# Gated convolution and mLSTM mixer block followed by routed top-two experts

A Trainium2 kernel in raw Bass, and a series of changes to it. Each change is traced through the code, then its result is given.

The kernel runs 640 tokens in five tiles of 128 through a gated convolution branch, mLSTM chains and an output projection, then normalises them into `h2` and routes each token to two of 16 experts. Sync loads weights through the three-part ring `raw`, act, dve and Pool split operands into high and low parts, and PE multiplies them into PSUM. The expert phase works on blocks of 128 rows, two per pair, with `pairs` read at run time: Pool gathers tokens into `xg`, act and dve evacuate results into the two slots of `yy`, and `store_y` sends each slot to `y_d`. `h2_out` earlier fills the overflow blocks of `y_d` with rows of `h2`, so that every row holds data before Pool gathers two rows per token into `ya` and `yb`. Hand-placed semaphores order the engines and the DMAs; `y_st[s]` counts completed DMAs into `y_d`, 16 for each: the stores of slot `s` and the fills with `n % 2 == s`.

## The inputs

The reference program's inputs, by name, type and shape:

~~~text
x_prompt: float32 [1, 128, 1024]
x_sample: float32 [1, 512, 1024]
state_C: float32 [1, 1, 2, 4, 128, 128]
state_n: float32 [1, 1, 2, 4, 128]
state_m: float32 [1, 1, 2, 4]
c: float32 [1, 1024]
c_ctx: float32 [1024]
norm1_g: float32 [1, 1024]
w_ada: float32 [1, 1024, 6144]
b_ada: float32 [1, 6144]
w_in: float32 [1, 1024, 5136]
b_in: float32 [1, 5136]
b_gates: float32 [1, 2, 2, 4]
w_dw: float32 [1, 31, 512]
b_dw: float32 [1, 512]
conv_ln_g: float32 [1, 512]
conv_ln_b: float32 [1, 512]
w_conv_out: float32 [1, 512, 1024]
mlstm_hn_g: float32 [1, 512]
w_mlstm_out: float32 [1, 512, 1024]
w_o: float32 [1, 1024, 1024]
norm2_g: float32 [1, 1024]
w_rg: float32 [1, 1024, 4]
b_rg: float32 [1, 4]
w_re: float32 [1, 1024, 16]
b_re: float32 [1, 16]
w_e_gate: float32 [1, 16, 1024, 256]
w_e_up: float32 [1, 16, 1024, 256]
w_e_down: float32 [1, 16, 256, 1024]
norm_final_g: float32 [1024]
~~~

## The kernel

This version passes the check below. Parts that the changes do not touch are left out, as marked.

~~~python
from contextlib import ExitStack
import concourse.bass as bass
from concourse import mybir
P = 128
D = 1024
KT = D // P
TP, TL = 128, 512
T = TP + TL
NT = T // P
HALF = T // 2
H, HD = 4, 128
DI = H * HD
CT = DI // P
CK = 31
PADW = CK // 2
GW = 64
ROWS = TL // GW
PITCH = GW + PADW
U0 = PADW
U1 = PADW + TP + PADW
UW = U1 + ROWS * PITCH
YW = UW - 2 * PADW
NE, GE, NG = 16, 4, 4
DE = 256
CAP = P
OVER = 9
NB = NE + OVER
NS = NB + NB % 2
FILL = (NS - NE) // 2
CH = 2048
NRAW = 3
EPS = 1e-6
QS = HD ** -0.5
NEG = -1e30
F32, F32R, BF16, I32 = mybir.dt.float32, mybir.dt.float32r, mybir.dt.bfloat16, mybir.dt.int32
ALU = mybir.AluOpType
ACT = mybir.ActivationFunctionType
AX = mybir.AxisListType.X
MUL, ADD, SUB, MAX, MIN = ALU.mult, ALU.add, ALU.subtract, ALU.max, ALU.min
V_CTX, V_C, V_G1, V_BSH, V_BSC, V_BA, V_BGA, V_BQ, V_BK, V_BV, V_BO, V_BMA, V_BMB, V_BDW, V_LG, V_LB, V_HN, NV = (
    0, 8, 16, 24, 32, 40, 44, 48, 52, 56, 60, 64, 72, 80, 84, 88, 92, 96)
C_A, C_GA, C_Q, C_K, C_V, C_O, C_IF = 0, 512, 1024, 1536, 2048, 2560, 3072
C_MA, C_MB = C_IF + 16, C_IF + 16 + D
def units():
    u = [("ada", n) for n in range(8)]
    ada = iter(range(8, 24))
    def z(kind, n, with_ada=True):
        for i in range(n):
            u.append((kind, i))
            if with_ada and kind not in ("gmb",) or (with_ada and i < 2):
                k = next(ada, None)
                if k is not None:
                    u.append(("ada", k))
    for i in range(2):
        u.append(("ga", i))
        u.append(("a", i))
        u.append(("ada", next(ada)))
    for kind, n in (("v", 2), ("k", 2), ("q", 2), ("gma", 4), ("o", 2)):
        z(kind, n)
    for i in range(4):
# ... lines 61 to 67 left out
UNITS = units()
G0 = len(UNITS)
WCOL = {"a": C_A, "ga": C_GA, "q": C_Q, "k": C_K, "v": C_V, "o": C_O, "gma": C_MA, "gmb": C_MB}
ZKINDS = tuple(WCOL)
# ... lines 72 to 84 left out
TILES, TILES_OF = psum_tiles()
TILE_AT = {m: n for n, m in enumerate(TILES)}
UNIT_AT = {m: n for n, m in enumerate(UNITS)}
def chunk_order(first):
    return [0, 1, 2, 3, 4] if first == 0 else [0, 4, 3, 2, 1]
def build(nc, a, out):
    top = ExitStack()
    block_stack = ExitStack()
    def sem(name):
        return top.enter_context(nc.semaphore(name))
    def keep(name, shape, dt=F32):
        return top.enter_context(nc.sbuf_tensor(name, shape, dt))
    mod_d = nc.dram_tensor("mod_d", [4, 4 * D], F32, kind="Internal").ap()
    h2_d = nc.dram_tensor("h2_d", [T, D], F32, kind="Internal").ap()
    y_d = nc.dram_tensor("y_d", [NS * CAP, D], F32, kind="Internal").ap()
# ... lines 100 to 121 left out
    K = 1024
    spans = []
    def place(name, at, shape, dt=F32):
        with ExitStack() as s:
            if at:
                s.enter_context(nc.sbuf_tensor(f"gap_{name}", [P, int(at)], mybir.dt.uint8))
            t = s.enter_context(nc.sbuf_tensor(name, shape, dt))
        return t
# ... lines 130 to 194 left out
    row_i = place("row_i", R0 + 3 * K + 64, [P, NT, 2], I32)
    slot_i = place("slot_i", R0 + 3 * K + 128, [P, NS], I32)
    expert_i = place("expert_i", R0 + 4 * K + 640, [P, NS], I32)
    pairs_i = place("pairs_i", R0 + 4 * K + 768, [P, 1], I32)
    sel5 = place("sel5", R0 + 3 * K + 320, [5, 2, P])
    h2t = place("h2t", 40 * K, [P, 2, KT, P])
    r1 = place("r1", 48 * K, [P, 20, NT * NE])
    oa = place("oa", 56 * K, [P, 2, NT, P], BF16)
    ob = place("ob", 59 * K, [P, 2, NT, 2, NS], BF16)
    obh = place("obh", 62 * K, [P, NT, NS])
    orow = place("orow", 64 * K, [P, NS - NE, NE])
    picks = place("picks", 65 * K, [P, NT, NE], BF16)
    h2 = place("h2", 20 * K, [P, NT, D])
    scol = place("scol", R0 + 4 * K + 512, [5, 2])
    tokcol = place("tokcol", R0 + 4 * K + 576, [P, 1])
# ... lines 210 to 230 left out
    psum = top.enter_context(nc.psum_tensor("psum", [P, 8, 512], F32))
# ... lines 232 to 254 left out
    gsum_done = sem("gsum_done")
    gate_abs, gate_ln, gate_max = sem("gate_abs"), sem("gate_ln"), sem("gate_max")
    gate_rows, gate_pe, gate_tables = sem("gate_rows"), sem("gate_pe"), sem("gate_tables")
    r_done = sem("r_done")
    st_done, st_free = sem("st_done"), sem("st_free")
    w_done = sem("w_done")
    p_done = sem("p_done")
    mm_done = sem("mm_done")
    t_done = sem("t_done")
    num_done = sem("num_done")
    cout_st, m_st = sem("cout_st"), sem("m_st")
    hn_inv, hn_rstd, hn_scaled, hn_pe, hmt_done = (
        sem(n) for n in ("hn_inv", "hn_rstd", "hn_scaled", "hn_pe", "hmt_done"))
    o_done = sem("o_done")
    conv_step, ln_pe, ln_cent, ln_sq, ln_inv, ln_rstd, ln_norm, ln_y = (
        sem(n) for n in ("conv_step", "ln_pe", "ln_cent", "ln_sq", "ln_inv", "ln_rstd", "ln_norm", "ln_y"))
    sga_done = sem("sga_done")
    b_hi, b_lo = sem("b_hi"), sem("b_lo")
    ab_done, ab_free = sem("ab_done"), sem("ab_free")
    m_sum, m_hi, m_lo = sem("m_sum"), sem("m_hi"), sem("m_lo")
    gb_in = [sem(f"gb_in{i}") for i in range(2)]
    gb_pe, gb_free, gb_dve = sem("gb_pe"), sem("gb_free"), sem("gb_dve")
    bsc_done = sem("bsc_done")
    x2_in, x2_done = sem("x2_in"), sem("x2_done")
    wo_done, wo_free = sem("wo_done"), sem("wo_free")
    h2_ss, h2_inv, h2_rstd, h2_dve, h2_pe, h2_ev, lg_done, lg_free = (
        sem(n) for n in ("h2_ss", "h2_inv", "h2_rstd", "h2_dve", "h2_pe", "h2_ev", "lg_done", "lg_free"))
    h2_st = sem("h2_st")
    rt_x, rt_exp, rt_pe = sem("rt_x"), sem("rt_exp"), sem("rt_pe")
    picked, hots, tables = sem("picked"), sem("hots"), sem("tables")
    e_hi, e_lo, d_hi, d_lo, e_used = (sem(n) for n in ("e_hi", "e_lo", "d_hi", "d_lo", "e_used"))
    slot_set = sem("slot_set")
    xg_in = [sem(f"xg_in{i}") for i in range(2)]
    xt_done, x_hi, x_lo = sem("xt_done"), sem("x_hi"), sem("x_lo")
    gu_done, sil_done, act_done, at_done, a_hi, a_lo, dn_done = (
        sem(n) for n in ("gu_done", "sil_done", "act_done", "at_done", "a_hi", "a_lo", "dn_done"))
    y_act, y_dve = sem("y_act"), sem("y_dve")
    y_st = [sem(f"y_st{i}") for i in range(2)]
    yg_in = [sem(f"yg_in{i}") for i in range(NT)]
    f_scaled, f_both, f_gated, f_sum, f_ss, f_inv, f_rstd, f_out = (
        sem(n) for n in ("f_scaled", "f_both", "f_gated", "f_sum", "f_ss", "f_inv", "f_rstd", "f_out"))
    f_st = sem("f_st")
    VROWS = [(V_CTX, a["c_ctx"]), (V_C, a["c"][0]), (V_G1, a["norm1_g"][0]),
             (V_BSH, a["b_ada"][0, 0:2 * D]), (V_BA, a["b_in"][0, C_A:C_Q]), (V_BQ, a["b_in"][0, C_Q:C_IF]),
             (V_BMA, a["b_in"][0, C_MA:C_MB + D]), (V_BDW, a["b_dw"][0]), (V_LG, a["conv_ln_g"][0]),
             (V_LB, a["conv_ln_b"][0]), (V_HN, a["mlstm_hn_g"][0])]
    def wsrc(kind, i):
        if kind == "ada":
            return a["w_ada"][0, :, i * 256:(i + 1) * 256].rearrange("(k p) n -> p k n", p=P)
        if kind in WCOL:
            c = WCOL[kind] + i * 256
            return a["w_in"][0, :, c:c + 256].rearrange("(k p) n -> p k n", p=P)
        if kind in ("wc", "wm"):
            w = a["w_conv_out" if kind == "wc" else "w_mlstm_out"]
            return w[0, :, i * 512:(i + 1) * 512].rearrange("(k p) n -> p k n", p=P)
        return a["w_o"][0, :, i * 256:(i + 1) * 256].rearrange("(k p) n -> p k n", p=P)
    def chunk(t, slot, rows):
        return t[:, slot, :].rearrange("p (k n) -> p k n", k=rows)
    def lat(plane, width):
        return conv[:, plane, width:width + ROWS * PITCH].rearrange("p (r w) -> p r w", w=PITCH)[:, :, 0:GW]
    def accp(c):
        return 4 if c == 0 else c - 1
    CHAINS = [(h, d) for h in range(H) for d in range(2)]
    hooks = {}
    def raw_owner(g):
        return (g - G0) % 3
    def raw_landed(eng, g):
        eng.wait_ge(raw_in[g % NRAW], 16 * (g // NRAW + 1))
    VEC_IN = 16 * (len(VROWS) + 1)
    GATE_IN = 16 * 8 + 32
    def chunk_used(eng, g):
        kind, i = UNITS[g]
        if TILES_OF[g]:
            eng.wait_ge(z_done, TILES_OF[g][-1][0] + 1)
        elif kind in ("wc", "wm"):
            eng.wait_ge(ab_done, 8 * (i + 1))
        else:
            eng.wait_ge(wo_done, NT * (i + 1))
    def split_matmuls(pe, dst, pairs):
        n = 3 * len(pairs)
        k = 0
        for lh, ll, rh, rl in pairs:
            for left, right in ((lh, rh), (lh, rl), (ll, rh)):
                mm = pe.matmul(dst, left, right, start=(k == 0), stop=(k == n - 1))
                k += 1
        return mm
    def load_mod(eng, j):
        if j >= 2:
            eng.wait_ge(gb_pe, 4 * (j - 1))
        eng.dma_start(mk[0:4, j % 2, :], mod_d[:, j * D:(j + 1) * D]).then_inc(gb_in[j % 2], 16)
        eng.dma_start(mk[4:5, j % 2, :], a["b_ada"][0:1, (j + 2) * D:(j + 3) * D]).then_inc(gb_in[j % 2], 16)
    def h2_out(act, t):
        act.wait_ge(h2_dve, t + 1)
        act.dma_start(h2_d[t * P:(t + 1) * P, :], h2[:, t, :]).then_inc(h2_st, 16)
        for n in range(t, NS - NE, NT):
            act.dma_start(y_d[(NE + n) * CAP:(NE + n + 1) * CAP, :], h2[:, t, :]).then_inc(y_st[n % 2], 16)
        if t >= 2:
            act.wait_ge(lg_done, t - 1)
        for q in range(2):
            act.wait_ge(h2_pe, 2 * t + q + 1)
            act.activation(h2t[:, t % 2, 4 * q:4 * q + 4, :],
                           psum[:, (2 * t + q) % 4, :].rearrange("p (k n) -> p k n", k=4), ACT.Copy).then_inc(h2_ev, 1)
    def routing(dve, then):
        four = lambda n: r1[:, n, 0:80].rearrange("p (t g e) -> p t g e", t=NT, g=NG)
        full = lambda n: r1[:, n, 0:80].rearrange("p (t e) -> p t e", t=NT)
        col = lambda n: r1[:, n, 0:NT]
        over = lambda ap, w: ap.unsqueeze(2).to_broadcast([P, NT, w])
        desc = r1[:, 19, 0:NG]
        then(dve.tensor_scalar(desc, iota[:, 0:NG], -1.0, float(NG), MUL, ADD))
        def first_max(src, top, hot, t1, t2):
            then(dve.tensor_reduce(top, src, AX, MAX))
            then(dve.tensor_tensor(t1, src, over(top, NG), ALU.is_ge))
            then(dve.tensor_tensor(t1, t1, desc.unsqueeze(1).to_broadcast([P, NT, NG]), MUL))
            then(dve.tensor_reduce(t2, t1, AX, MAX))
            then(dve.tensor_tensor(hot, t1, over(t2, NG), ALU.is_equal))
        gl, el = lg[:, :, 0:NG], lg[:, :, NG:20].rearrange("p t (g e) -> p t g e", g=NG)
        first_max(gl, col(2), plane(3, NG), plane(4, NG), col(5))
        dve.tensor_tensor(rexp[0], gl, over(col(2), NG), SUB).then_inc(rt_x, 1)
        then(dve.tensor_tensor(four(6), el, plane(3, NG).unsqueeze(3).to_broadcast([P, NT, NG, GE]), MUL))
        then(dve.tensor_reduce(plane(7, GE), four(6).rearrange("p t g e -> p t e g"), AX, ADD))
        first_max(plane(7, GE), col(8), plane(9, GE), plane(4, GE), col(5))
        then(dve.scalar_tensor_tensor(out=plane(10, GE), in0=plane(9, GE), scalar=NEG, in1=plane(7, GE), op0=MUL, op1=ADD))
        first_max(plane(10, GE), col(11), plane(12, GE), plane(4, GE), col(5))
        dve.tensor_tensor(r1[:, 1, 0:NT], col(11), col(8), SUB).then_inc(rt_x, 1)
        for n, hot in ((13, 9), (14, 12)):
            then(dve.tensor_tensor(four(n), plane(3, NG).unsqueeze(3).to_broadcast([P, NT, NG, GE]),
                                   plane(hot, GE).unsqueeze(2).to_broadcast([P, NT, NG, GE]), MUL))
# ... lines 382 to 389 left out
        dve.wait_ge(rt_pe, 1)
        pos, q, cnt, ov, incl, base, blk, s = full(2), full(6), r1[:, 7, 0:NE], r1[:, 8, 0:NE], r1[:, 9, 0:NE], r1[:, 10, 0:NE], full(11), full(12)
        then(dve.tensor_copy(pos, psum[:, 5, 0:NT * NE].rearrange("p (t e) -> p t e", t=NT)))
        then(dve.tensor_copy(cnt, psum[:, 5, NT * NE:(NT + 1) * NE]))
        then(dve.tensor_scalar(q, pos, float(CAP), None, ALU.is_ge))
        then(dve.tensor_scalar(ov, cnt, float(CAP), None, ALU.is_gt))
        for k in range(2, -(-T // CAP)):
            then(dve.scalar_tensor_tensor(out=q, in0=pos, scalar=float(k * CAP), in1=q, op0=ALU.is_ge, op1=ADD))
            then(dve.scalar_tensor_tensor(out=ov, in0=cnt, scalar=float(k * CAP), in1=ov, op0=ALU.is_gt, op1=ADD))
        then(dve.tensor_tensor_scan(incl, ones[:, 0:NE], ov, 0.0, MUL, ADD))
        then(dve.tensor_tensor(base, incl, ov, SUB))
        then(dve.scalar_tensor_tensor(out=base, in0=base, scalar=float(NE - 1), in1=iota[:, 0:NE], op0=ADD, op1=SUB))
        wide = lambda ap: ap.unsqueeze(1).to_broadcast([P, NT, NE])
        then(dve.tensor_tensor(blk, q, wide(base), ADD))
        then(dve.tensor_scalar(full(15), q, 0.0, None, ALU.is_gt))
        then(dve.tensor_tensor(blk, blk, full(15), MUL))
        then(dve.tensor_tensor(blk, blk, wide(iota[:, 0:NE]), ADD))
        then(dve.scalar_tensor_tensor(out=s, in0=q, scalar=-float(CAP), in1=pos, op0=MUL, op1=ADD))
        for i, hot in enumerate((13, 14)):
            then(dve.tensor_tensor(full(15), full(hot), blk, MUL))
            then(dve.tensor_reduce(col(16), full(15), AX, ADD))
            then(dve.tensor_tensor(full(15), full(hot), s, MUL))
            then(dve.tensor_reduce(col(17), full(15), AX, ADD))
            then(dve.scalar_tensor_tensor(out=col(18), in0=col(16), scalar=float(CAP), in1=col(17), op0=MUL, op1=ADD))
            then(dve.tensor_copy(row_i[:, :, i], col(18)))
            then(dve.tensor_tensor(oa[:, i, :, :], iota[:, :].unsqueeze(1).to_broadcast([P, NT, P]), over(col(17), P),
                                   ALU.is_equal))
            then(dve.tensor_tensor(obh[:, :, :], iota[:, 0:NS].unsqueeze(1).to_broadcast([P, NT, NS]), over(col(16), NS),
                                   ALU.is_equal))
            then(dve.tensor_scalar(ob[:, i, :, 0, :], obh[:, :, :], tokcol[:, :], None, MUL))
            ins = dve.tensor_tensor(ob[:, i, :, 1, :], obh[:, :, :], over(iota[:, 0:NT], NS), MUL)
            if i == 0:
                then(ins)
        ins.then_inc(hots, 1)
        dve.wait_ge(hots, 1)
        over_e = r1[:, 17, 0:NS - NE]
        then(dve.tensor_tensor(orow[:, :, :], iota[:, 0:NS - NE].unsqueeze(2).to_broadcast([P, NS - NE, NE]),
                               incl.unsqueeze(1).to_broadcast([P, NS - NE, NE]), ALU.is_ge))
        then(dve.tensor_reduce(over_e, orow[:, :, :], AX, ADD))
        then(dve.tensor_scalar(over_e, over_e, float(NE - 1), None, MIN))
        dve.tensor_copy(expert_i[:, 0:NE], iota[:, 0:NE])
        dve.tensor_copy(expert_i[:, NE:NS], over_e)
        odds, pairs = r1[:, 18, 0:(NS - NE) // 2], r1[:, 18, 8:9]
        then(dve.tensor_scalar(odds, iota[:, 0:NS - NE:2], incl[:, NE - 1:NE], None, ALU.is_lt))
        then(dve.tensor_reduce(pairs, odds, AX, ADD))
        dve.tensor_copy(pairs_i[:, :], pairs)
        dve.wait_ge(rt_pe, 2)
        then(dve.tensor_copy(r1[:, 16, 0:2 * NS], psum[:, 6, 0:2 * NS]))
        then(dve.scalar_tensor_tensor(out=r1[:, 17, 0:NS], in0=r1[:, 16, NS:2 * NS], scalar=float(P), in1=r1[:, 16, 0:NS],
                                      op0=MUL, op1=ADD))
        dve.tensor_copy(slot_i[:, :], r1[:, 17, 0:NS]).then_inc(tables, 1)
    def pair_count(eng):
        eng.wait_ge(tables, 1)
        return eng.value_load(pairs_i[0:1, 0:1], min_val=0, max_val=(NS - NE) // 2) + NE // 2
    def over_pairs(eng, pairs, body):
        body(0, True, False)
        with eng.Fori(1, pairs - 1) as j:
            body(j, False, False)
        body(pairs - 1, False, True)
    def experts_pool(pool):
        pool.wait_ge(h2_st, 16 * NT)
        pairs = pair_count(pool)
        def carry(n, ap):
            pool.tensor_tensor(tick[:, n:n + 1], ap, ap, ADD)
        def gather(j, s, count):
            pool.tensor_copy(slot_b[:, s:s + 1], slot_i[:, bass.ds(count, 1)]).then_inc(slot_set, 1)
            pool.wait_ge(slot_set, count + 1)
            carry(0, slot_b[:, s:s + 1])
            pool.indirect_dma_start(out=xg[:, s, :], out_offset=None, in_=h2_d,
                                    in_offset=bass.IndirectOffsetOnAxis(ap=slot_b[:, s:s + 1], axis=0),
                                    bounds_check=T - 1).then_inc(xg_in[s], 16)
        def body(j, first, last):
            for s in range(2):
                b = 2 * j + s
                if not last:
                    pool.wait_ge(xt_done, 2 * b + 2)
                    carry(1, slot_i[:, 0:1])
                    gather(j + 1, s, b + 2)
                pool.wait_ge(d_hi, b + 1)
                pool.tensor_tensor((wl0, wl1)[s][:, 2, :], raw[:, (G0 + 2) % NRAW, :],
                                   (wh0, wh1)[s][:, 2, :].bitcast(F32), SUB).then_inc(d_lo, 1)
        gather(0, 0, 0)
        gather(0, 1, 1)
        over_pairs(pool, pairs, body)
        for i in range(2):
            pool.wait_ge(y_st[i], 16 * (pairs + FILL))
        carry(2, row_i[:, 0, 0:1])
        for t in range(NT):
            for i, buf in enumerate((ya, yb)):
                pool.indirect_dma_start(out=buf[:, t, :], out_offset=None, in_=y_d,
                                        in_offset=bass.IndirectOffsetOnAxis(ap=row_i[:, t, i:i + 1], axis=0),
                                        bounds_check=NS * CAP - 1).then_inc(yg_in[t], 16)
    block = top.enter_context(nc.Block())
    @block.sync
    def _(sp):
        for t in range(NT):
            src = a["x_prompt"][0] if t == 0 else a["x_sample"][0, (t - 1) * P:t * P, :]
            sp.dma_start(x5[:, t, :], src).then_inc(x_in, 16)
        for g, (kind, i) in enumerate(UNITS):
            if g >= NRAW:
                sp.wait_ge(lo_done, g - NRAW + 1)
            src = wsrc(kind, i)
            sp.dma_start(chunk(raw, g % NRAW, src.shape[1]), src).then_inc(raw_in[g % NRAW], 16)
        def block_weights(b, pick):
            for c, name in enumerate(("w_e_gate", "w_e_up", "w_e_down")):
                g = G0 + c
                if isinstance(b, int) and b == 0:
                    sp.wait_ge(lo_done, g - NRAW + 1)
                elif c == 2:
                    sp.wait_ge(d_lo, b)
                else:
                    sp.wait_ge(e_lo, 2 * b + c - 1)
                src = pick(a[name])
                sp.dma_start(chunk(raw, g % NRAW, src.shape[1]), src).then_inc(raw_in[g % NRAW], 16)
        for b in range(2):
            block_weights(b, lambda w: w[0, b, :, :].rearrange("(k p) n -> p k n", p=P))
        pairs = pair_count(sp)
        with sp.Fori(1, pairs) as j:
            for s in range(2):
                e = sp.value_load(expert_i[0:1, bass.ds(2 * j + s, 1)], min_val=0, max_val=NE - 1)
                block_weights(2 * j + s, lambda w: w[0, bass.ds(e, 1), :, :].rearrange("a (k p) n -> p (a k) n", p=P))
    @block.gpsimd
# ... lines 512 to 543 left out
    def _(pe):
        def turn(dst, src, n=P):
            return pe.transpose(dst, src, ident[0:n, 0:n])
# ... lines 547 to 561 left out
        def tiny(n):
            pe.wait_ge(z_free, TILE_AT["ada", n] + 1)
            for j in range(2):
                mm = pe.matmul(psum[:, 6, 4 * n + 2 * j:4 * n + 2 * j + 2], modrow[:, j * P:(j + 1) * P], sel4[:, :],
                               start=True, stop=True)
            mm.then_inc(tiny_done, 1)
        def open_tile(tile):
            if tile >= 2:
                pe.wait_ge(z_free, tile - 1)
            return 2 * (tile % 2)
        def gemm(tile, wh, wl, hook=None):
            p = open_tile(tile)
            for k in range(KT):
                pe.wait_ge(h_lo, k + 1)
                for x, (w, r) in enumerate(((wh(k), hh), (wh(k), hl), (wl(k), hh))):
                    for q in range(2):
                        mm = pe.matmul(psum[:, p + q, 0:HALF], w, r[:, k, q * HALF:(q + 1) * HALF],
                                       start=(k == 0 and x == 0), stop=(k == KT - 1 and x == 2))
                if hook:
                    hook(k)
            mm.then_inc(z_done, 1)
        def turn_tokens(kind, h):
            pe.wait_ge(z_free, TILE_AT[kind, h] + 1)
            n = h if kind == "v" else H + h
            if n:
                pe.wait_ge(turn_free, n)
            src = vt[:, h % 2, :] if kind == "v" else kt[:, h, :]
            for t in range(NT):
                mm = turn(flat[:, 4 * 512 + t * P:4 * 512 + (t + 1) * P], src[:, t * P:(t + 1) * P])
            mm.then_inc(turn_done, 1)
# ... lines 592 to 603 left out
        def exponents(ci):
            h, d = CHAINS[ci]
            if ci:
                pe.wait_ge(w_done, NT * ci)
            row = ident[0:64, 32 * d + h:32 * d + h + 1].to_broadcast([64, P])
            pe.matmul(psum[:, 4, :], row, rrow[:, P:T], start=True, stop=False)
            pe.matmul(psum[:, 4, :], identb[:, :], mask[:, d:d + 1, :].to_broadcast([P, 4, P]), start=False, stop=True)
            pe.matmul(psum[:, 5, 0:P], row, rrow[:, 0:P], start=True, stop=False)
            pe.matmul(psum[:, 5, 0:P], identb[:, :], mask[:, d, :], start=False, stop=True).then_inc(r_done, 1)
        def scores(ci):
            h, _ = CHAINS[ci]
            if ci:
                pe.wait_ge(num_done, NT * ci)
            for t in range(NT):
                mm = pe.matmul(flat[:, 6 * 512 + t * P:6 * 512 + (t + 1) * P], kt[:, h, t * P:(t + 1) * P],
                               qt[:, h, t * P:(t + 1) * P], start=True, stop=True)
            mm.then_inc(st_done, 1)
# ... lines 621 to 636 left out
        def chain_hook(ci):
            def run(k):
                if k == 0:
                    exponents(ci)
                    if CHAINS[ci][1] == 0:
                        scores(ci)
                elif k >= 3:
                    step(ci, k - 3)
            return run
        def heads_turn():
            pe.wait_ge(hn_scaled, 1)
            pe.wait_ge(num_done, NT * len(CHAINS))
            for h in range(H):
                if h:
                    pe.wait_ge(hmt_done, h)
                for t in range(NT):
                    mm = turn(flat[:, 6 * 512 + t * P:6 * 512 + (t + 1) * P], ktok[:, h, t, :])
                mm.then_inc(hn_pe, 1)
# ... lines 655 to 731 left out
        def broadcast(j):
            pe.wait_ge(gb_in[j % 2], 32 * (j // 2 + 1))
            pe.wait_ge(gb_dve, 1)
            if j:
                pe.wait_ge(gb_free, 4 * j)
            for v in range(2):
                for q in range(2):
                    pe.matmul(psum[:, 4 + 2 * v + q, :], sel5[:, v, :], mk[:, j % 2, q * 512:(q + 1) * 512],
                              start=True, stop=True).then_inc(gb_pe, 1)
# ... lines 741 to 760 left out
        for t in range(NT):
            pe.wait_ge(h2_dve, t + 1)
            for q in range(2):
# ... lines 764 to 768 left out
                for k in range(4):
                    mm = turn(psum[:, n % 4, k * P:(k + 1) * P], h2[:, t, (4 * q + k) * P:(4 * q + k + 1) * P])
                mm.then_inc(h2_pe, 1)
            pe.wait_ge(h2_ev, 2 * t + 2)
# ... lines 773 to 780 left out
        for t in range(NT):
            for s in range(t):
                pe.matmul(psum[:, 5, t * NE:(t + 1) * NE], onesb[:, :], picks[:, s, :], start=(s == 0), stop=False)
            pe.matmul(psum[:, 5, t * NE:(t + 1) * NE], upper[:, :], picks[:, t, :], start=(t == 0), stop=True)
        for t in range(NT):
            mm = pe.matmul(psum[:, 5, NT * NE:(NT + 1) * NE], onesb[:, :], picks[:, t, :], start=(t == 0),
                           stop=(t == NT - 1))
        mm.then_inc(rt_pe, 1)
        pe.wait_ge(hots, 1)
        for n in range(2 * NT):
            mm = pe.matmul(psum[:, 6, 0:2 * NS], oa[:, n // NT, n % NT, :], ob[:, n // NT, n % NT, :, :],
                           start=(n == 0), stop=(n == 2 * NT - 1))
        mm.then_inc(rt_pe, 1)
        def turn_x(j, s, b):
            pe.wait_ge(xg_in[s], 16 * j + 16)
            for q in range(2):
                if not (isinstance(b, int) and b == 0):
                    pe.wait_ge(x_lo, 2 * b + q - 1)
                for k in range(4):
                    mm = turn(psum[:, 2 + q, k * P:(k + 1) * P], xg[:, s, (4 * q + k) * P:(4 * q + k + 1) * P])
                mm.then_inc(xt_done, 1)
        def turn_act(b, first=False):
            pe.wait_ge(act_done, b + 1)
            if not first:
                pe.wait_ge(a_lo, b)
            for j in range(2):
                mm = turn(psum[:, 4, j * P:(j + 1) * P], act_[:, j * P:(j + 1) * P])
            mm.then_inc(at_done, 1)
# ... lines 809 to 822 left out
        turn_x(0, 0, 0)
        pairs = pair_count(pe)
        def body(j, first, last):
            for s in range(2):
                b = 2 * j + s
                start = first and s == 0
                if not start:
                    turn_act(b - 1, first and s == 1)
                if not (last and s == 1):
                    turn_x(j + s, 1 - s, b + 1)
                wh, wl = (wh0, wh1)[s], (wl0, wl1)[s]
                pe.wait_ge(e_lo, 2 * b + 2)
                pe.wait_ge(x_lo, 2 * b + 2)
                both = lambda w, k: w[:, 0:2, k * DE:(k + 1) * DE]
                split_matmuls(pe, psum[:, s, :], [(xh[:, s, k, :], xl[:, s, k, :], both(wh, k), both(wl, k))
                                                  for k in range(KT)]).then_inc(gu_done, 1)
                if not start:
                    down(1 - s, b - 1, first and s == 1)
        over_pairs(pe, pairs, body)
        turn_act(2 * pairs - 1)
        down(1, 2 * pairs - 1)
    @block.scalar
    def _(act):
        def raw_hi(g):
            raw_landed(act, g)
            if g >= 3:
                chunk_used(act, g - 3)
            act.activation(wh0[:, g % 3, :], raw[:, g % NRAW, :], ACT.Copy).then_inc(hi_done, 1)
# ... lines 851 to 886 left out
        def load_state(ci):
            h, d = CHAINS[ci]
            if ci >= 2:
                act.wait_ge(num_done, NT * (ci - 2) + 2)
            act.dma_start(cn0[:, ci % 2, 0:HD], a["state_C"][0, 0, d, h]).then_inc(state_in[ci % 2], 16)
            act.dma_start(cn0[:, ci % 2, HD:HD + 1], a["state_n"][0, 0, d, h].rearrange("(p o) -> p o", o=1)).then_inc(state_in[ci % 2], 16)
        def turned(kind, h):
            n = h if kind == "v" else H + h
            act.wait_ge(turn_done, n + 1)
            src = flat[:, 4 * 512:4 * 512 + T].rearrange("p (t n) -> p t n", t=NT)
            dst = vtok[:, h, :, 0:HD] if kind == "v" else ktok[:, h, :, :]
            act.activation(dst, src, ACT.Copy).then_inc(turn_free, 1)
        def gates():
            act.wait_ge(gate_abs, 1)
            act.activation(gz[0:64, 2, :], gz[0:64, 2, :], ACT.Exp, scale=-1.0).then_inc(act_step, 1)
            act.wait_ge(act_step, 1)
            act.activation(gz[0:64, 2, :], gz[0:64, 2, :], ACT.Ln, bias=1.0).then_inc(gate_ln, 1)
        def gates2():
            act.wait_ge(gate_max, 1)
            for d in range(2):
                act.dma_start(out["new_m"][0, 0, d].rearrange("(h o) -> h o", o=1),
                              mend[32 * d:32 * d + H, :]).then_inc(m_st, 16)
            act.activation(gz[64:128, 4, :], gz[0:64, 1, :], ACT.Exp)
            act.activation(gz[0:64, 3, :], gz[0:64, 3, :], ACT.Exp, scale=-1.0).then_inc(gate_rows, 1)
# ... lines 911 to 914 left out
            def weights(i):
                n, c = NT * ci + i, order[i]
                if n >= 2:
                    act.wait_ge(p_done, n - 1)
                src = psum[:, 4, (c - 1) * P:c * P] if c else psum[:, 5, 0:P]
                act.activation(wt[:, n % 2, :], src, ACT.Exp, bias=tokg[:, 0, c, col:col + 1]).then_inc(w_done, 1)
# ... lines 921 to 951 left out
            def z(dst, func, base, **more):
                act.activation(halves(dst), pair(tile), func, bias=bias(base), **more).then_inc(z_free, 1)
# ... lines 954 to 1024 left out
        for g, (kind, i) in enumerate(UNITS):
# ... lines 1026 to 1042 left out
            if kind == "wc":
# ... lines 1044 to 1046 left out
                if i == 1:
# ... lines 1048 to 1059 left out
                    act.dma_start(rb[:, 0:NG], a["b_rg"][0:1, :].to_broadcast([P, NG])).then_inc(late_in, 16)
                    act.dma_start(rb[:, NG:20], a["b_re"][0:1, :].to_broadcast([P, NE])).then_inc(late_in, 16)
                raw_hi(g + 3)
            if (kind, i) == ("wm", 1):
# ... lines 1064 to 1072 left out
            act.activation(hsqr[:, :], x2[:, t, :], ACT.Square, accum_out=rms[:, 16 + t:17 + t]).then_inc(h2_ss, 1)
            act.wait_ge(h2_inv, t + 1)
            act.activation(rms[:, 24 + t:25 + t], rms[:, 24 + t:25 + t], ACT.Sqrt).then_inc(h2_rstd, 1)
        for t in range(NT):
            h2_out(act, t)
        for n in range(2):
            act.wait_ge(rt_x, n + 1)
            src = rexp[n]
            act.activation(src, src, ACT.Exp).then_inc(rt_exp, 1)
        def w_hi(s, j, b, c, first=False):
            g = G0 + c
            act.wait_ge(raw_in[g % NRAW], 16 * (g // NRAW + 1) + 16 * b)
            if not first and c < 2:
                act.wait_ge(gu_done, b - 1)
            elif not first:
                act.wait_ge(e_used, b - 1)
            act.activation((wh0, wh1)[s][:, c, :], raw[:, g % NRAW, :], ACT.Copy).then_inc(d_hi if c == 2 else e_hi, 1)
        def x_high(s, b, q, first=False):
            act.wait_ge(xt_done, 2 * b + q + 1)
            if not first:
                act.wait_ge(gu_done, b - 1)
            act.activation(xh[:, s, 4 * q:4 * q + 4, :], psum[:, 2 + q, :].rearrange("p (k n) -> p k n", k=4),
                           ACT.Copy).then_inc(x_hi, 1)
        def a_high(b, first=False):
            act.wait_ge(at_done, b + 1)
            if not first:
                act.wait_ge(e_used, b)
            act.activation(ah[:, :, :], psum[:, 4, 0:DE].rearrange("p (j n) -> p j n", j=2), ACT.Copy).then_inc(a_hi, 1)
        def y_left(s, j, b, first=False):
            act.wait_ge(e_used, b + 1)
            if not first:
                act.wait_ge(y_st[s], 16 * (j + FILL))
            act.activation(yy[:, s, 0:512], psum[:, 5, :], ACT.Copy).then_inc(y_act, 1)
        def store_y(s, b):
            act.wait_ge(y_act, b + 1)
            act.wait_ge(y_dve, b + 1)
            act.dma_start(y_d[bass.ds(b * CAP, CAP), :], yy[:, s, :]).then_inc(y_st[s], 16)
        act.wait_ge(wo_done, 4 * NT)
        for c in range(3):
            w_hi(0, 0, 0, c, True)
        for q in range(2):
            x_high(0, 0, q, True)
        act.wait_ge(h2_st, 16 * NT)
        act.wait_ge(y_st[0], 16 * FILL)
        act.wait_ge(y_st[1], 16 * FILL)
        pairs = pair_count(act)
        def body(j, first, last):
            for s in range(2):
                b = 2 * j + s
                start = first and s == 0
                if not start:
                    a_high(b - 1, first)
                if not (last and s == 1):
                    for q in range(2):
                        x_high(1 - s, b + 1, q, start)
                if not first:
                    store_y(s, b - 2)
                if not start:
                    w_hi(s, j, b, 2, first)
                if not (last and s == 1):
                    for c in range(2):
                        w_hi(1 - s, j + s, b + 1, c, start)
                act.wait_ge(gu_done, b + 1)
                if not start:
                    act.wait_ge(act_done, b)
                act.activation(sil[:, :], psum[:, s, 0:DE], ACT.Silu).then_inc(sil_done, 1)
                if not start:
                    y_left(1 - s, j if s else j - 1, b - 1, first)
        over_pairs(act, pairs, body)
        a_high(2 * pairs - 1)
        store_y(0, 2 * pairs - 2)
        y_left(1, pairs - 1, 2 * pairs - 1)
        store_y(1, 2 * pairs - 1)
        for t in range(NT + 1):
            if t < NT:
                act.wait_ge(yg_in[t], 32)
# ... lines 1149 to 1163 left out
    def _(dve):
        steps = [0]
        def then(ins):
            steps[0] += 1
            ins.then_inc(dve_step, 1)
            dve.wait_ge(dve_step, steps[0])
# ... lines 1170 to 1207 left out
        def conv_input(c):
            dve.wait_ge(z_free, TILE_AT["a", c] + 1)
            dve.tensor_tensor(conv[:, c, U0:U0 + TP], at[:, c % 2, 0:TP], sgt[:, c % 2, 0:TP], MUL)
            dve.tensor_tensor(lat(c, U1), at[:, c % 2, TP:T].rearrange("p (r w) -> p r w", w=GW),
                              sgt[:, c % 2, TP:T].rearrange("p (r w) -> p r w", w=GW), MUL).then_inc(u_done, 1)
# ... lines 1213 to 1274 left out
        NSTEP = NT * len(CHAINS)
        where = [(ci, i, chunk_order(CHAINS[ci][1])[i]) for ci in range(len(CHAINS)) for i in range(NT)]
        def weigh(n):
            ci, i, c = where[n]
            h, d = CHAINS[ci]
            dve.wait_ge(w_done, n + 1)
            dve.wait_ge(st_free, h + 1)
            if n >= 2:
                dve.wait_ge(mm_done, n - 1)
            last = 0 if d else P - 1
            ins = dve.tensor_tensor(pt[:, n % 2, :], st[:, c * P:(c + 1) * P], wt[:, n % 2, :], MUL)
            if i < NT - 1:
                ins = dve.tensor_scalar(kw[:, n % 2, :], ktok[:, h, c, :], wt[:, n % 2, last:last + 1], None, MUL)
            ins.then_inc(p_done, 1)
# ... lines 1289 to 1356 left out
        def merged_low(m):
            dve.wait_ge(m_hi, m + 1)
            dve.tensor_tensor(ml[:, m, :], mrg[:, m % 2, 0, :], mh[:, m, :].bitcast(F32), SUB).then_inc(m_lo, 1)
# ... lines 1360 to 1388 left out
        def add_mixed(n):
            i, t = n // NT, n % NT
            v, cols = min(t, 1), slice(i * 256, (i + 1) * 256)
            dve.wait_ge(wo_done, n + 1)
            dve.tensor_tensor(tmp[:, n % 2, :], psum[:, n % 4, 0:256], bg1[:, v, cols], MUL).then_inc(wo_free, 1)
            dve.wait_ge(wo_free, n + 1)
            ins = dve.tensor_tensor(x2[:, t, cols], x2[:, t, cols], tmp[:, n % 2, :], ADD)
            ins.then_inc(x2_done if i == 3 else dve_step, 1)
            if i < 3:
                steps[0] += 1
        for n in range(3 * NT):
            add_mixed(n)
        for t in range(NT + 1):
            if t < NT:
                add_mixed(3 * NT + t)
            if t:
                m = t - 1
                v = min(m, 1)
                dve.wait_ge(h2_ss, m + 1)
                then(dve.tensor_scalar(rms[:, 24 + m:25 + m], rms[:, 16 + m:17 + m], 1.0 / D, EPS, MUL, ADD))
                dve.reciprocal(rms[:, 24 + m:25 + m], rms[:, 24 + m:25 + m]).then_inc(h2_inv, 1)
                dve.wait_ge(h2_rstd, m + 1)
                then(dve.scalar_tensor_tensor(out=h2[:, m, :], in0=x2[:, m, :], scalar=rms[:, 24 + m:25 + m],
                                              in1=bsc[:, v, :], op0=MUL, op1=MUL))
                dve.tensor_tensor(h2[:, m, :], h2[:, m, :], bsh[:, v, :], ADD).then_inc(h2_dve, 1)
        for t in range(NT):
            dve.wait_ge(lg_done, t + 1)
            dve.tensor_tensor(lg[:, t, :], psum[:, 4, 0:20], rb[:, :], ADD).then_inc(lg_free, 1)
        routing(dve, then)
        def w_lo(s, b, c):
            g = G0 + c
            dve.wait_ge(e_hi, 2 * b + c + 1)
            dve.tensor_tensor((wl0, wl1)[s][:, c, :], raw[:, g % NRAW, :], (wh0, wh1)[s][:, c, :].bitcast(F32),
                              SUB).then_inc(e_lo, 1)
        def x_low(s, b, q):
            dve.wait_ge(x_hi, 2 * b + q + 1)
            dve.tensor_tensor(xl[:, s, 4 * q:4 * q + 4, :], psum[:, 2 + q, :].rearrange("p (k n) -> p k n", k=4),
                              xh[:, s, 4 * q:4 * q + 4, :].bitcast(F32), SUB).then_inc(x_lo, 1)
        def a_low(b):
            dve.wait_ge(a_hi, b + 1)
            dve.tensor_tensor(al[:, :, :], psum[:, 4, 0:DE].rearrange("p (j n) -> p j n", j=2), ah[:, :, :].bitcast(F32),
                              SUB).then_inc(a_lo, 1)
        def y_right(s, j, b, first=False):
            dve.wait_ge(e_used, b + 1)
            if not first:
                dve.wait_ge(y_st[s], 16 * (j + FILL))
            dve.tensor_copy(yy[:, s, 512:D], psum[:, 6, :]).then_inc(y_dve, 1)
        w_lo(0, 0, 0)
        w_lo(0, 0, 1)
        x_low(0, 0, 0)
        x_low(0, 0, 1)
        pairs = pair_count(dve)
        def body(j, first, last):
            for s in range(2):
                b = 2 * j + s
                start = first and s == 0
                if not start:
                    a_low(b - 1)
                if not (last and s == 1):
                    for q in range(2):
                        x_low(1 - s, b + 1, q)
                    for c in range(2):
                        w_lo(1 - s, b + 1, c)
                dve.wait_ge(sil_done, b + 1)
                if not start:
                    dve.wait_ge(at_done, b)
                dve.tensor_tensor(act_[:, :], psum[:, s, DE:2 * DE], sil[:, :], MUL).then_inc(act_done, 1)
                if not start:
                    y_right(1 - s, j if s else j - 1, b - 1, first)
        over_pairs(dve, pairs, body)
        a_low(2 * pairs - 1)
        y_right(1, pairs - 1, 2 * pairs - 1)
        for t in range(NT + 1):
            if t < NT:
                v = min(t, 1)
                dve.wait_ge(f_scaled, t + 1)
                dve.scalar_tensor_tensor(out=yo[:, t, :], in0=yb[:, t, :], scalar=wgt[:, t, 1:2], in1=ya[:, t, :],
# ... lines 1466 to 1479 left out
_INS = ["x_prompt", "x_sample", "state_C", "state_n", "state_m", "c", "c_ctx", "norm1_g", "w_ada", "b_ada", "w_in", "b_in",
        "b_gates", "w_dw", "b_dw", "conv_ln_g", "conv_ln_b", "w_conv_out", "mlstm_hn_g", "w_mlstm_out", "w_o", "norm2_g",
        "w_rg", "b_rg", "w_re", "b_re", "w_e_gate", "w_e_up", "w_e_down", "norm_final_g"]
_OUTS = [("y_prompt", (1, TP, D)), ("y_sample", (1, TL, D)), ("new_C", (1, 1, 2, H, HD, HD)), ("new_n", (1, 1, 2, H, HD)),
         ("new_m", (1, 1, 2, H))]
def kernel(**inputs):
# ... lines 1486 to 1490 left out
    for name in _INS:
        x = np.ascontiguousarray(inputs[name])
        arrays[f"in_{name}"] = x
        a[name] = nc.dram_tensor(f"in_{name}", x.shape, mybir.dt.from_np(x.dtype), kind="ExternalInput").ap()
    for name, shape in _OUTS:
        out[name] = nc.dram_tensor(f"out_{name}", shape, F32, kind="ExternalOutput").ap()
# ... lines 1497 to 1500 left out
~~~

## The check

Each version is built for the chip and then run in the instruction-level simulator with its race detector on. The run must end, and the outputs must be finite and agree with the reference within bounds. A version can fail by a data race (a PSUM bank conflict among them), a semaphore race, a deadlock, NaN or inf, wrong values, a read of memory that it has not written, or a refusal by the build. The simulator fills memory that was never written with NaN and refuses most reads of bytes that still belong to an earlier tile.

## Change 1, to the kernel above

~~~diff
--- before.py
+++ after.py
@@ -283,7 +283,7 @@
     rt_x, rt_exp, rt_pe = sem("rt_x"), sem("rt_exp"), sem("rt_pe")
     picked, hots, tables = sem("picked"), sem("hots"), sem("tables")
     e_hi, e_lo, d_hi, d_lo, e_used = (sem(n) for n in ("e_hi", "e_lo", "d_hi", "d_lo", "e_used"))
-    slot_set = sem("slot_set")
+    slot_set, y_filled = sem("slot_set"), sem("y_filled")
     xg_in = [sem(f"xg_in{i}") for i in range(2)]
     xt_done, x_hi, x_lo = sem("xt_done"), sem("x_hi"), sem("x_lo")
     gu_done, sil_done, act_done, at_done, a_hi, a_lo, dn_done = (
@@ -347,7 +347,7 @@
         act.wait_ge(h2_dve, t + 1)
         act.dma_start(h2_d[t * P:(t + 1) * P, :], h2[:, t, :]).then_inc(h2_st, 16)
         for n in range(t, NS - NE, NT):
-            act.dma_start(y_d[(NE + n) * CAP:(NE + n + 1) * CAP, :], h2[:, t, :]).then_inc(y_st[n % 2], 16)
+            act.dma_start(y_d[(NE + n) * CAP:(NE + n + 1) * CAP, :], h2[:, t, :]).then_inc(y_filled, 16)
         if t >= 2:
             act.wait_ge(lg_done, t - 1)
         for q in range(2):
@@ -472,7 +472,7 @@
         gather(0, 1, 1)
         over_pairs(pool, pairs, body)
         for i in range(2):
-            pool.wait_ge(y_st[i], 16 * (pairs + FILL))
+            pool.wait_ge(y_st[i], 16 * pairs)
         carry(2, row_i[:, 0, 0:1])
         for t in range(NT):
             for i, buf in enumerate((ya, yb)):
@@ -1101,7 +1101,7 @@
         def y_left(s, j, b, first=False):
             act.wait_ge(e_used, b + 1)
             if not first:
-                act.wait_ge(y_st[s], 16 * (j + FILL))
+                act.wait_ge(y_st[s], 16 * j)
             act.activation(yy[:, s, 0:512], psum[:, 5, :], ACT.Copy).then_inc(y_act, 1)
         def store_y(s, b):
             act.wait_ge(y_act, b + 1)
@@ -1113,8 +1113,7 @@
         for q in range(2):
             x_high(0, 0, q, True)
         act.wait_ge(h2_st, 16 * NT)
-        act.wait_ge(y_st[0], 16 * FILL)
-        act.wait_ge(y_st[1], 16 * FILL)
+        act.wait_ge(y_filled, 16 * (NS - NE))
         pairs = pair_count(act)
         def body(j, first, last):
             for s in range(2):
@@ -1431,7 +1430,7 @@
         def y_right(s, j, b, first=False):
             dve.wait_ge(e_used, b + 1)
             if not first:
-                dve.wait_ge(y_st[s], 16 * (j + FILL))
+                dve.wait_ge(y_st[s], 16 * j)
             dve.tensor_copy(yy[:, s, 512:D], psum[:, 6, :]).then_inc(y_dve, 1)
         w_lo(0, 0, 0)
         w_lo(0, 0, 1)
~~~

The change makes the fill DMAs of `h2_out` signal a new semaphore, `y_filled`, and drops `FILL` from every wait on `y_st`. Two things are to be checked: whether each wait on `y_st[s]` asks for exactly the `store_y` completions its reader needs, and whether act's wait on `y_filled` puts all fills of `y_d` before the first `store_y` and the gathers into `ya` and `yb`.

In `body` act calls `store_y(s, b - 2)` for j ≥ 1, and two closing calls add one store per slot, so `y_st[s]` ends at 16 * pairs. `y_left` and `y_right` receive `1 - s` and `j if s else j - 1`. At s = 1 they write slot 0 for block 2j, after the stores of blocks 0, 2, ..., 2j - 2: j stores, against a wait for `16 * j`. At s = 0 they write slot 1 for block 2j - 1, after j - 1 stores, and receive j - 1. The closing calls pass pairs - 1 for pairs - 1 stores. Act issued each awaited store earlier, so every count is exact and reachable, and Pool's `16 * pairs` covers all stores.

NS - NE is 10. `range(t, NS - NE, NT)` gives two fills for each of five t, so `y_filled` ends at 160, exactly `16 * (NS - NE)`; no fill can be missing at that count. Act waits for it before `over_pairs`, hence before issuing any `store_y`. Pool's gathers wait for those stores to land, so they follow the fills too.

Verdict: it passes the check.

Result: the version passed the check.

## Change 2, to the kernel above

~~~diff
--- before.py
+++ after.py
@@ -1431,7 +1431,7 @@
         def y_right(s, j, b, first=False):
             dve.wait_ge(e_used, b + 1)
             if not first:
-                dve.wait_ge(y_st[s], 16 * (j + FILL))
+                dve.wait_ge(y_st[s], 16 * j)
             dve.tensor_copy(yy[:, s, 512:D], psum[:, 6, :]).then_inc(y_dve, 1)
         w_lo(0, 0, 0)
         w_lo(0, 0, 1)
~~~

The change lowers the count that `y_right` awaits on `y_st[s]` from `16 * (j + FILL)` to `16 * j`. Two things are to be checked: whether the new count is reached only after the previous `store_y` from slot `s` has finished reading `yy[:, s, 512:D]`, and whether the closing `y_right(1, pairs - 1, 2 * pairs - 1)` is likewise ordered after the last earlier store from slot 1.

FILL is 5. `h2_out` puts five fills on each `y_st`, and act waits for 80 on both before `over_pairs`. In `body` with j = 1, s = 0, act issues `store_y(0, 0)`, which reads `yy[:, 0, :]` and raises `y_st[0]` from 80 to 96. In s = 1 of the same j, dve calls `y_right(0, 1, 2)`, which writes `yy[:, 0, 512:D]`. Its wait is `16 * j`, here 16, a count that the fills alone have passed.

Act's `y_left(0, 1, 2)` does wait for 96, but it stands after the Silu whose `sil_done` dve awaits, so dve does not inherit that order. The Trainium skill's DMA page states that only the full completion count means that all data of a transfer has landed. Dve may overwrite the half of `yy` that the store is still reading: a data race.

For the closing call, `store_y(1, 2 * pairs - 3)` brings `y_st[1]` to 80 + 16 * (pairs - 1), while the wait asks 80 less, five stores too few. The same order is missing there, but j = 1 meets it first.

Verdict: it fails with a data race.

Result: the version failed with a data race.

~~~text
RaceCondition: Single-core race (core 0)
WRITE(yy) without proper synchronization with prior op READ(yy) that updates y_st0 to 96, but this WRITE only waited on y_st0 >= 80. The prior op is SDMA packets on HWDGE queue of Activation (qActDynamicHW) engines 0,1,2,3,4,5,6,7,8,9,10,11,12,13,14,15 (#107 on engine 0).
Prior Instruction I-6240 : ACT DMACopy out=[dt.float32@y_d_set:R[Activation_tmp_6238][[1024, 128], [1, 1024]], R64[Activation_bcreg1_lo:Activation_bcreg1_hi]] in=[dt.float32@yy_set:[[2048, 128], [1, 1024]], R64[Activation_bcreg1_lo:Activation_bcreg1_hi]] queue=qActDynamicHW mode=Copy oob_is_err=True cce_op=AluOpType.bypass single_packet=False ant_dge_precooked=True  update:S[y_st0]+=16
[cut]
~~~

## Change 3, to the kernel above

~~~diff
--- before.py
+++ after.py
@@ -472,7 +472,7 @@
         gather(0, 1, 1)
         over_pairs(pool, pairs, body)
         for i in range(2):
-            pool.wait_ge(y_st[i], 16 * (pairs + FILL))
+            pool.wait_ge(y_st[i], 16 * pairs)
         carry(2, row_i[:, 0, 0:1])
         for t in range(NT):
             for i, buf in enumerate((ya, yb)):
~~~

The change lowers the count that `experts_pool` awaits on each `y_st[i]` before its final gathers from `16 * (pairs + FILL)` to `16 * pairs`. Two things are to be checked: whether that count is reached only once every `store_y` of slot `i` has landed in `y_d`, and whether every row of `y_d` named by `row_i` is complete before the gathers into `ya` and `yb` read it.

Each `y_st[i]` receives five fills from `h2_out`, 80 in all, and then pairs stores, so it ends at 16 * (pairs + 5). Pool now waits for `16 * pairs`, reached after pairs - 5 stores. `pair_count` adds `NE // 2`, so pairs is at least 8; at 8 the wait for 128 passes after three of a slot's eight stores.

Pool's last wait in its loop is for `d_hi` at 2 * pairs, raised by act's `w_hi(s, j, b, 2, first)` in the last body at s = 1. Act issues `store_y(0, 2 * pairs - 2)` and `store_y(1, 2 * pairs - 1)` only after `over_pairs`. Neither has to be issued, let alone landed, when Pool moves on.

The gathers take `in_=y_d` with `bounds_check=NS * CAP - 1`, so any block may be read. The fills cover blocks 16 to 25 only; at pairs = 8 the last stores are the first writers of blocks 14 and 15. Act also issues `store_y(1, 2 * pairs - 3)` just before that `w_hi`, and only the closing `y_left` and `y_right` await its landing. The gather on Pool's queue reads `y_d` unordered against these stores on act's queue, which is a data race.

Verdict: it fails with a data race.

Result: the version failed with a data race.

~~~text
RaceCondition: Single-core race (core 0)
READ(y_d) without proper synchronization with prior op WRITE(y_d) that updates y_st1 to 208, but this READ only waited on y_st1 >= 192. Both are SDMA packets (numbered per (queue, engine) ring, over the whole run, in the order their producers registered them): prior is packets on HWDGE queue of Activation (qActDynamicHW) engines 0,1,2,3,4,5,6,7,8,9,10,11,12,13,14,15 (#122 on engine 0); current is packet #18 on SWDGE queue 0 (qPoolDynamic) engine 0: different DMA queues, and nothing but a waited semaphore orders packets across queues. Remedy: wait the earlier DMA's semaphore before issuing the  [cut]
[cut]
~~~
